# A change to a kernel

A Trainium2 kernel in Tile. Each change is traced through the code before it is run; then its result is given, and at the end why.

## The inputs

From the reference program:

~~~python
D_MODEL = 1024
BATCH = 1
SEQ = 1024
DEPTH = 2
N_A = DEPTH // 2
N_B = DEPTH - N_A
A_HEADS = 8
A_QK_DIM = D_MODEL // 2 // A_HEADS
A_V_DIM = D_MODEL // A_HEADS
A_QK_W = A_HEADS * A_QK_DIM
A_V_W = A_HEADS * A_V_DIM
A_IN_WIDTH = 2 * A_QK_W + A_V_W + 2 * A_HEADS + A_V_W
A_CHUNK = 128
B_HEADS = 8
B_Q_LORA = 384
B_KV_LORA = 256
B_NOPE = 128
B_ROPE = 64
B_V = 128
B_QBLOCK = 128
ROPE_THETA = 10000.0
D_FF = 4 * D_MODEL
EPS = 1e-6
kernel_name = "yoco_mlstm_mla_sandwich_adaln"
~~~

The reference program's inputs, by name, type and shape:

~~~text
x: float32 [1, 1024, 1024]
c: float32 [1, 1024]
positions: int32 [1, 1024]
ada_w: float32 [2, 1024, 6144]
ada_b: float32 [2, 6144]
norm_g: float32 [2, 4, 1024]
a_w_in: float32 [1, 1024, 3088]
a_gate_b: float32 [1, 2, 8]
a_head_g: float32 [1, 8, 128]
a_w_out: float32 [1, 1024, 1024]
kv_ada_w: float32 [1024, 2048]
kv_ada_b: float32 [2048]
kv_norm_g: float32 [1024]
kv_w_a: float32 [1024, 320]
kv_latent_g: float32 [256]
kv_w_b: float32 [256, 2048]
b_w_q_a: float32 [1, 1024, 384]
b_q_latent_g: float32 [1, 384]
b_w_q_b: float32 [1, 384, 1536]
b_w_out: float32 [1, 1024, 1024]
mlp_w1: float32 [2, 1024, 4096]
mlp_w2: float32 [2, 4096, 1024]
~~~

## The kernel

This version passes the check below. Parts that the changes do not touch are left out, as marked.

~~~python
from contextlib import ExitStack, nullcontext
from itertools import count, cycle
import concourse.bass as bass
import concourse.tile as tile
from concourse import mybir
from concourse.masks import make_identity
from concourse._compat import with_exitstack
F32 = mybir.dt.float32
F32R = mybir.dt.float32r
BF16 = mybir.dt.bfloat16
I32 = mybir.dt.int32
AF = mybir.ActivationFunctionType
ALU = mybir.AluOpType
AX = mybir.AxisListType
P = 128
D = 1024
S = 1024
H = 512
KD = D // P
NH = 8
DFF = 4096
EPS = 1e-6
VE = 130
PI = 3.141592653589793
K4 = 24
HD = 8
WS = 8
RAW = 4
TMP = 3
TMC = 6
PRIO = 300
TWO_PI_PARTS = (
    6.3125,
    -0.029296875,
    -1.7881393432617188e-05,
    6.332993507385254e-08,
    2.4374458007514477e-10,
    -6.608047442568932e-13,
    2.463307335887066e-16,
)
def drain(*gens):
    for g in gens:
        for _ in g:
            pass
def twice(g):
    for _ in g:
        yield
        yield
def weave_n(main, fill, per):
    acc = 0.0
    for v in main:
        acc += per
        while acc >= 1.0:
            acc -= 1.0
            next(fill, None)
        yield v
def weave(main, fill, per):
    acc = 0.0
    for _ in main:
        acc += per
        while acc >= 1.0:
            acc -= 1.0
            next(fill, None)
        yield
    yield from fill
@with_exitstack
def kernel_body(
    ctx: ExitStack,
    tc: tile.TileContext,
    x: bass.AP,
    c: bass.AP,
    positions: bass.AP,
    ada_w: bass.AP,
    ada_b: bass.AP,
    norm_g: bass.AP,
    a_w_in: bass.AP,
    a_gate_b: bass.AP,
    a_head_g: bass.AP,
    a_w_out: bass.AP,
    kv_ada_w: bass.AP,
    kv_ada_b: bass.AP,
    kv_norm_g: bass.AP,
    kv_w_a: bass.AP,
    kv_latent_g: bass.AP,
    kv_w_b: bass.AP,
    b_w_q_a: bass.AP,
    b_q_latent_g: bass.AP,
    b_w_q_b: bass.AP,
    b_w_out: bass.AP,
    mlp_w1: bass.AP,
    mlp_w2: bass.AP,
    inv_freq: bass.AP,
    out: bass.AP,
):
    nc = tc.nc
    sb = ctx.enter_context(tc.tile_pool(name="sb", bufs=1))
    pp = ctx.enter_context(tc.tile_pool(name="pp", bufs=1, space=bass.MemoryType.PSUM))
    dr = ctx.enter_context(tc.tile_pool(name="dr", bufs=1, space=bass.MemoryType.DRAM))
    uid = count()
    ts = lambda i, n: slice(i * n, (i + 1) * n)
    def k4(dt=F32):
        t = sb.tile([P, 1024], dt, tag="k4", bufs=K4, name=f"k4_{next(uid)}")
        return t
    def k4v(dt=F32, b=512):
        return k4(dt).rearrange("p (a b) -> p a b", b=b)
    def hd(dt=F32):
        return sb.tile([P, 1024], dt, tag="hd", bufs=HD, name=f"hd_{next(uid)}")
    def hdv(dt=F32, b=512):
        return hd(dt).rearrange("p (a b) -> p a b", b=b)
    def raw(dt=F32):
        return sb.tile([P, 1024], dt, tag="raw", bufs=RAW, name=f"raw_{next(uid)}")
    def tmp(dt=F32):
        return sb.tile([P, 512], dt, tag="tmp", bufs=TMP, name=f"tmp_{next(uid)}")
    def tmc(dt=F32):
        return sb.tile([P, 512], dt, tag="tmc", bufs=TMC, name=f"tmc_{next(uid)}")
    def tma():
        return sb.tile([P, 512], F32, tag="tma", bufs=1, name=f"tma_{next(uid)}")
    def small(n, dt=F32):
        return sb.tile([P, n], dt, tag=f"sm{n}", bufs=6, name=f"sm_{next(uid)}")
# ... lines 120 to 128 left out
        return sb.tile(shape, dt, tag=name, bufs=1, name=name)
# ... lines 130 to 178 left out
    def wsplit(r, n):
        hi = sb.tile([P, 1024], F32R, tag="ws", bufs=WS, name=f"wh_{next(uid)}")
        lo = sb.tile([P, 1024], F32R, tag="ws", bufs=WS, name=f"wl_{next(uid)}")
# ... lines 182 to 247 left out
    nc.scalar.activation(cond, ccol, AF.Exp, scale=-1.0)
# ... lines 249 to 260 left out
    col = lambda i, n: cols[:, i : i + n]
    NG = lambda l, i: col(l * 32 + i * 8, 8)
    AB, KVB, KVG, HG, KVL, QL, GB = 64, 160, 176, 184, 192, 194, 197
# ... lines 264 to 282 left out
    def ada_turn(acc, bias, dst):
# ... lines 284 to 288 left out
        nc.vector.tensor_add(dst, s, bias)
        yield
    late, apart = [False], [False]
    def ada_chunk(w, c0, bias, dst):
# ... lines 293 to 316 left out
        yield from ada_turn(acc, bias, dst)
    def ada_part(l, part):
        for j in (2 * part, 2 * part + 1):
            yield from ada_chunk(
                ada_w[l], j * 512, col(AB + l * 48 + j * 4, 4), ada[:, l, ts(j, 4)]
            )
    def ada_kv(part):
        for j in (2 * part, 2 * part + 1):
            yield from ada_chunk(kv_ada_w, j * 512, col(KVB + j * 4, 4), kvada[:, ts(j, 4)])
# ... lines 326 to 328 left out
    def gain(i, g, scale):
        nc.vector.scalar_tensor_tensor(mods[:, i], scale, 1.0, g, ALU.add, ALU.mult)
# ... lines 331 to 360 left out
    def rsqrt_(y, v, t):
        nc.scalar.activation(t, v, AF.Ln)
        nc.scalar.activation(y, t, AF.Exp, scale=-0.5)
# ... lines 364 to 394 left out
    def split_mod(hi, lo, u, sh):
# ... lines 396 to 398 left out
        else:
            nc.scalar.activation(hi, u, AF.Identity, bias=sh)
# ... lines 401 to 430 left out
    def squares_x0(xt, st):
        junk = sb.tile([P, 1024], F32, tag="ws", bufs=WS, name=f"sq_{next(uid)}")
        for t in range(4):
            nc.scalar.activation(junk, xt[t], AF.Square, accum_out=st[:, t : t + 1])
    def rms_x1(x1):
        st = small(8)
        for g in range(2):
            for t in range(4):
                junk = tmc()
                nc.scalar.activation(
                    junk, x1[g][t], AF.Square, accum_out=st[:, 4 * g + t : 4 * g + t + 1]
# ... lines 442 to 551 left out
    def og0(hf, alloc):
        hf.gs = FH(F32, alloc)
        for k in range(NH):
            pt = proj_fm(w_in, 2064 + k * P, hf.h, one_pm if hf.i and k % 2 else ps)
            g = hf.gs[k]
            nc.scalar.activation(g, pt, AF.Exp, scale=-1.0)
            nc.scalar.activation(g, g, AF.Ln, bias=1.0)
            nc.scalar.activation(g, g, AF.Exp, scale=-1.0)
            yield
    c4 = lambda t: t[0:8].rearrange("p (c t) -> p c t", t=P)
    def gates0(hf):
# ... lines 563 to 565 left out
        nc.vector.tensor_scalar(t1, gp[0:8], col(GB, 1)[0:8], None, ALU.add)
        nc.vector.tensor_copy(t3, gp[32:40])
        nc.vector.tensor_scalar(t2, t3, col(GB + 1, 1)[0:8], None, ALU.add)
# ... lines 569 to 571 left out
        nc.scalar.activation(e, e, AF.Exp, scale=-1.0)
# ... lines 573 to 594 left out
        nc.scalar.activation(wi, wi, AF.Exp)
        nc.vector.tensor_sub(v4(ws_), v4(a), v4(M)[:, :, P - 1 : P].to_broadcast([8, 4, P]))
        nc.scalar.activation(ws_, ws_, AF.Exp)
        nc.vector.tensor_add(enm, b, M)
        nc.scalar.activation(enm, enm, AF.Exp, scale=-1.0)
# ... lines 600 to 618 left out
        return sb.tile(shape, F32, tag=tag, bufs=n, name=f"{tag}_{next(uid)}")
    def intra0(hf):
        hf.PT = []
        hf.dec = const_rot("dec", [P, 4, 4])
        for p_ in range(4):
# ... lines 624 to 626 left out
            for r in range(2):
# ... lines 628 to 635 left out
                for j in range(4):
                    nc.scalar.activation(
                        E[r][:, ts(j, P)], pt[:, ts(j, P)], AF.Exp,
                        bias=hf.gc[:, j, hh : hh + 1],
# ... lines 640 to 657 left out
    def split_o(hf):
        hf.o = Split()
        for b in range(4):
            o, g = hf.PT[b], hf.gs.t[b]
            for i in range(2):
                nc.vector.scalar_tensor_tensor(
                    o[:, i], o[:, i], col(HG + 2 * b + i, 1), g[:, i], ALU.mult, ALU.mult
# ... lines 665 to 801 left out
    class Mlp:
# ... lines 803 to 842 left out
        def second(self, p_, ops):
            def load():
# ... lines 845 to 856 left out
                t = sb.tile([P, 1024], F32R, tag="ws", bufs=WS, name=f"wv_{next(uid)}")
# ... lines 858 to 974 left out
        def up_cols(self, half, y, fs, i, last):
# ... lines 976 to 991 left out
            def load():
# ... lines 993 to 997 left out
                w = [
                    sb.tile([P, 1024], F32R, tag="ws", bufs=WS, name=f"wk_{next(uid)}").rearrange(
# ... lines 1000 to 1072 left out
    def mlp(l, hf, y, sizes, rows=False, wino=False):
# ... lines 1074 to 1094 left out
        def hidden_pair(f, G):
# ... lines 1096 to 1108 left out
            def load_b():
# ... lines 1110 to 1113 left out
                t = sb.tile([P, 1024], F32R, tag="ws", bufs=WS, name=f"wv_{next(uid)}")
# ... lines 1115 to 1165 left out
        started, held = set(), {}
# ... lines 1167 to 1184 left out
                if key not in held:
                    if not last:
                        held.clear()
                    held[key] = [
                        wload([(0, 0, wcols(w2, g * 512, 512, f, 2))], 512) for f in fs[::2]
                    ]
                return held[key]
            def block(pt, ws, t, s=slice(0, 512)):
                for q, f in enumerate(fs):
                    w, (hh, hl) = ws[q // 2], hids[f]
                    mm3(
                        pt, hh[:, ts(t, P)], hl[:, ts(t, P)], w[0][:, q % 2, s], w[1][:, q % 2, s],
                        q == 0, q == G - 1,
                    )
            def one(ws):
                for n, (t, h) in enumerate([(0, 1), (1, 1)] if i == 1 else [(i, 0), (i, 1)]):
                    if n:
                        yield "within"
                    ws_ = ws if i == 1 else ws[h]
                    if (t, h) == (3, 1):
                        for e in range(2):
                            pt, s = pc()[:, :256], ts(e, 256)
                            block(pt, ws_, t, s)
                            accumulate((t, h), y.t[t][:, h, s], pt)
                        return
                    pt = pc()
                    block(pt, ws_, t)
                    accumulate((t, h), y.t[t][:, h], pt)
            def out(ws):
                for t in range(t0, t1):
                    if t % 2 == 0:
                        if t > t0:
                            yield "within"
                        b2 = pm()
                    block(b2[:, t % 2], ws, t)
                    if t % 2:
                        for e in range(2):
                            accumulate((t - 1 + e, g), y.t[t - 1 + e][:, g], b2[:, e])
            return load, one if final else out
        def up_cols(fs, i, last):
            G = len(fs)
            n = KD // G
            def out(w):
                for m in range(i * n, (i + 1) * n):
                    if m % 2 == 0:
                        if m > i * n:
                            yield "within"
                        b2 = pm()
                    pt = b2[:, m % 2]
                    for q, f in enumerate(fs):
                        c_ = ts(m - i * n, P)
                        mm3(pt, w[0][:, q, c_], w[1][:, q, c_], *hids[f], q == 0, q == G - 1)
                    if m % 2:
                        accumulate(m, y.t[m // 2], b2)
            return lambda: wload([(0, 0, wcols(w2, i * n * P, n * P, fs[0], G))], n * P), out
        up = up_rows if rows else up_cols
        steps, prev, f0 = [], [], 0
        for G in sizes:
            fs = list(range(f0, f0 + G))
            f0, done = f0 + G, 0
            for i in range(G):
                if not wino:
                    steps.append(hidden(fs[i]))
                elif i % 2 == 0:
                    pair = hidden_pair(fs[i], G)
                    steps.append(pair[0])
                else:
                    steps.append(pair[1])
                while done * G < ((i + 1) * len(prev) if not wino else (i + 1) // 2 * 2 * len(prev)):
                    steps.append(up(prev, done, False))
                    done += 1
            prev = fs
        steps += [up(prev, i, True) for i in range(len(prev))]
        ready = []
        for n in range(len(steps) + AHEAD):
            if n < len(steps):
                ready.append(steps[n][0]())
            if n >= AHEAD:
                yield from steps[n - AHEAD][1](ready.pop(0))
                yield steps[(n - AHEAD + 1) % len(steps)][1].__name__
    perm = selW[:, 0]
    both, both_perm = selW[:, 1], selW[:, 2]
    def rope_perm():
        for q in range(4):
            s = ts(q, 32)
            nc.vector.tensor_copy(perm[:, s], ident[:, ts(q ^ 1, 32)])
            nc.vector.tensor_add(both[:, s], ident[:, s], ident[:, ts(q ^ 2, 32)])
            nc.vector.tensor_add(both_perm[:, s], ident[:, ts(q ^ 1, 32)], ident[:, ts(q ^ 3, 32)])
    def rope(pt, hf):
        hi, lo, t1 = tmc(F32R), tmc(F32R), tmc()
        split_mod(hi, lo, pt, None)
        nc.vector.tensor_mul(t1, pt, hf.cs[:, 0])
        yield
        p2 = pc()
        nc.tensor.matmul(p2, perm, lo, start=True, stop=False)
        nc.tensor.matmul(p2, perm, hi, start=False, stop=True)
        t2 = tmc()
        nc.vector.tensor_mul(t2, p2, hf.cs[:, 1])
        nc.vector.tensor_add(t1, t1, t2)
        return t1
    def rope_key(u, hf, b):
        hi, lo, t1, t2 = tmc(F32R), tmc(F32R), tmc(), tmc()
        split_mod(hi, lo, u, b)
        yield
        for t, w, i in ((t1, both, 0), (t2, both_perm, 1)):
            p = pc()
            nc.tensor.matmul(p, w, lo, start=True, stop=False)
            nc.tensor.matmul(p, w, hi, start=False, stop=True)
            nc.vector.tensor_mul(t, p, hf.cs[:, i])
        nc.vector.tensor_add(t1, t1, t2)
        return t1
    lw = scratch([6, 2, P, D], "lw")
    lbias = const([P, 6 + 112], F32, "lbias")
    def latent_weights():
        v = wcols(kv_w_a, 256, 64)
        views = [[(0, wcols(kv_w_a, m * P))] for m in range(2)] + [[(0, v), (64, v)]]
        views += [[(0, wcols(b_w_q_a[0], m * P))] for m in range(3)]
        for b, vs in enumerate(views):
            A, sh = (Akv, kvada[:, 0:8]) if b < 3 else (Aq, adac(1, SH1))
            r = [tmc(), tmc()]
            cols_ = lambda t: t.rearrange("p (a b) -> p a b", b=P)
            for c0, v in vs:
                for i in range(2):
                    nc.sync.dma_start(cols_(r[i])[:, :, c0 : c0 + v.shape[2]], v[:, ts(i, 4)])
            yield
            acc = tma()[:, :P]
            of = lambda k: r[k // 4][:, ts(k % 4, P)]
            with paced():
                nc.vector.tensor_scalar(acc, of(0), sh[:, 0:1], None, ALU.mult)
                for k in range(1, KD):
                    nc.vector.scalar_tensor_tensor(
                        acc, of(k), sh[:, k : k + 1], acc, ALU.mult, ALU.add
                    )
            hi = sb.tile([P, 1024], F32R, tag="ws", bufs=WS, name=f"wh_{next(uid)}")
            lo = sb.tile([P, 1024], F32R, tag="ws", bufs=WS, name=f"wl_{next(uid)}")
            for k in range(KD):
                nc.scalar.activation(of(k), of(k), AF.Identity, scale=A[:, k : k + 1])
            for i in range(2):
                nc.scalar.copy(hi[:, ts(i, 512)], r[i])
                nc.vector.tensor_sub(lo[:, ts(i, 512)], r[i], hi[:, ts(i, 512)].bitcast(F32))
            for i, t in enumerate((hi, lo)):
                if b == 2:
                    f = lambda t: t.rearrange("p (a b) -> p a b", b=P)[:, :, ts(i, 64)]
                    nc.gpsimd.dma_start(f(lw[b, 0]), f(t).bitcast(F32))
                else:
                    nc.gpsimd.dma_start(lw[b, i], t.bitcast(F32))
            for _ in range(3 if b == 0 else 2):
                yield "wait"
            pt = pc()
            nc.tensor.transpose(pt[:, :P], acc, ident)
            n = 64 if b == 2 else P
            nc.vector.reduce_sum(lbias[:n, b : b + 1], pt[:n, :P], axis=AX.X)
            if n < P:
                nc.vector.memset(lbias[n:P, b : b + 1], 0.0)
    kkd = scratch([2, P, H], "kkd")
    def latent(hf, behind):
        ready = []
        def load(b):
            with tc.high_priority(PRIO):
                w = []
                for i in range(1 if b == 2 else 2):
                    t = raw(F32R) if i else None
                    if i == 0:
                        t = sb.tile([P, 1024], F32R, tag="ws", bufs=WS, name=f"lw_{next(uid)}")
                    nc.sync.dma_start(t.bitcast(F32), lw[b, i])
                    w.append(t.rearrange("p (a b) -> p a b", b=P))
# ... lines 1351 to 1389 left out
        def based(o, m):
            nc.scalar.activation(o, scaled(o, m), AF.Identity, bias=lb(m))
# ... lines 1392 to 1415 left out
        with paced():
            for m in range(2):
                u = ck[:, m]
                nc.vector.scalar_tensor_tensor(u, u, col(KVL + m, 1), rstd_k, ALU.mult, ALU.mult)
                split_mod(hi[:, m], lo[:, m], u, None)
        hf.ckv = ([hi[:, m] for m in range(2)], [lo[:, m] for m in range(2)])
        yield 2
        rstd = last_of(rs)
        yield 0
        ah, al, b = k4v(F32R), k4v(F32R), k4v(F32R)
        his, los = [ah[:, 0], ah[:, 1], b[:, 0]], [al[:, 0], al[:, 1], b[:, 1]]
        for m in range(3):
            u = cq[m]
            nc.vector.scalar_tensor_tensor(u, u, col(QL + m, 1), rstd, ALU.mult, ALU.mult)
            split_mod(his[m], los[m], u, None)
        hf.cq = (his, los)
        if not hf.i:
            behind()
        yield 1
    SCALE = float((128 + 64) ** -0.5)
    wkvb, wqb = kv_w_b, b_w_q_b[0]
    oT = scratch([D, S], "oT")
    def w_pair_kv(p_):
        return wload([(0, 0, wcols(wkvb, p_ * 512, 512, 0, 2))], 512)
    def w_pair_n(p_):
        b0 = p_ * 384
        return wload(
            [(0, 0, wcols(wqb, b0, P, 0, 3)), (0, P, wcols(wqb, b0 + 192, P, 0, 3))], 256
        )
    def w_pair_r(p_):
        b0 = p_ * 384
        return wload(
            [(0, 0, wcols(wqb, b0 + P, 64, 0, 3)), (0, 64, wcols(wqb, b0 + 320, 64, 0, 3))], P
        )
    def k_half(kn, w, hf):
        for r in range(2):
            pt = ps()
            for k in range(2):
                s = slice(r * 256, r * 256 + P)
                mm3(pt, w[0][:, k, s], w[1][:, k, s], hf.ckv[0][k], hf.ckv[1][k], k == 0, k == 1)
            split_mod(kn[r][0], kn[r][1], pt, None)
    def v_half(w, hf, to):
        vs = []
        hi, lo = to
        for t2 in range(2):
            pt = (ps() if t2 else pc()).rearrange("p (a b) -> p a b", b=256)
            for i in range(2):
                t = t2 * 2 + i
                for k in range(2):
                    mv = lambda a: a[:, k].rearrange("p (r z n) -> p r z n", r=2, z=2)[:, :, 1]
                    mm3(
                        pt[:, i], hf.ckv[0][k][:, ts(t, P)], hf.ckv[1][k][:, ts(t, P)],
                        mv(w[0]), mv(w[1]), k == 0, k == 1,
                    )
            s = ts(t2, 2)
            split_mod(hi[:, s], lo[:, s], pt, None)
        for t in range(4):
            vs.append((hi[:, t], lo[:, t]))
        return vs
    def query_rotary(qr):
        T = k4v(F32R)
        hi = tmp(F32R)
        nc.scalar.copy(hi, qr)
        nc.vector.tensor_copy(T[0:64, 0], hi[0:64].bitcast(F32))
        nc.vector.tensor_copy(T[64:128, 1], hi[64:128].bitcast(F32))
        nc.vector.tensor_sub(T[64:128, 0], qr[0:64], hi[0:64].bitcast(F32))
        nc.vector.tensor_sub(T[0:64, 1], qr[64:128], hi[64:128].bitcast(F32))
        return T
    def score_mm(o2, kk, q, kn, i):
        qn, T = q
        qs = ts(i % 4, P)
        n = (i + 1) * P
        qh, ql, qT = qn[:, 0, qs], qn[:, 1, qs], T[:, qs]
        for g in range((n + 511) // 512):
            w = min(512, n - g * 512)
            o = o2(g)
            ks = slice(g * 512, g * 512 + w)
            kh, kl = kn[0][:, ks], kn[1][:, ks]
            nc.tensor.matmul(o[:, :w], ql, kh, start=True, stop=False)
            nc.tensor.matmul(o[:, :w], qh, kl, start=False, stop=False)
            nc.tensor.matmul(o[:, :w], qT, kk[1][:, ks], start=False, stop=False)
            nc.tensor.matmul(o[:, :w], qT, kk[0][:, ks], start=False, stop=False)
            if g == i // 4:
                nc.tensor.matmul(o[:, ts(i % 4, P)], identb, maskA, start=False, stop=False)
            nc.tensor.matmul(o[:, :w], qh, kh, start=False, stop=True)
    def softmax(f, pr, n):
        m, l = small(1), small(1)
        nc.vector.reduce_max(m, f, axis=AX.X, negate=True)
        nc.vector.tensor_scalar(m, m, SCALE, None, ALU.mult)
        nc.scalar.activation(pr[:, :n], f, AF.Exp, bias=m, scale=SCALE, accum_out=l)
        nc.vector.reciprocal(l, l)
        nc.vector.tensor_scalar(pr[:, :n], pr[:, :n], l, None, ALU.mult)
    def scores(kk, unit):
        (_, q, kn, _), j = unit
        prs = []
        if j < 2:
            st = pm()
            pr = raw().rearrange("p (a b) -> p a b", b=512)
            for e in range(2):
                score_mm(lambda g: st[:, e], kk, q, kn, 2 * j + e)
            for e in range(2):
                n = (2 * j + e + 1) * P
                prompt(softmax)(st[:, e, :n], pr[:, e], n)
                prs.append(pr[:, e])
        else:
            for e in range(2):
                st = pm()
                n = (2 * j + e + 1) * P
                score_mm(lambda g: st[:, g], kk, q, kn, 2 * j + e)
                pr = raw()
                prompt(softmax)(st.rearrange("p a b -> p (a b)")[:, :n], pr, n)
                prs.append(pr)
        return prs
    kd = scratch([NH, 2, P, S], "kd")
    vd = scratch([NH, 2, P, S], "vd")
    qd = scratch([NH, P, 2 * H], "qd")
    td = scratch([4, P, 2 * H], "td")
    flat = lambda t: t.rearrange("p a b -> p (a b)").bitcast(F32)
    def prepare_pair(p_, hf):
        wr, wkv = w_pair_r(p_), w_pair_kv(p_)
        yield 0
        wn, pt = w_pair_n(p_), pc()
        for k in range(3):
            mm3(pt, wr[0][:, k], wr[1][:, k], hf.cq[0][k], hf.cq[1][k], k == 0, k == 2)
        rp = rope(pt, hf)
        next(rp)
        kt = [k4v(F32R) for _ in range(2)]
        kn = [(t[:, 0], t[:, 1]) for t in kt]
        k_half(kn, wkv, hf)
        for r in range(2):
            for i in range(2):
                nc.sync.dma_start(kd[2 * p_ + r, i, :, ts(hf.i, H)], kn[r][i].bitcast(F32))
        yield 1
        vt = [k4v(F32R, 256) for _ in range(2)]
        v = v_half(wkv, hf, vt)
        for r in range(2):
            for i in range(2):
                nc.sync.dma_start(
                    vd[2 * p_ + r, i, :, ts(hf.i, H)].rearrange("p (t e) -> p t e", e=P),
                    vt[i][:, :, ts(r, P)].bitcast(F32),
                )
        qn = []
        for r in range(2):
            t = k4v(F32R)
            pt = pc() if r else ps()
            for k in range(3):
                s = ts(r, P)
                mm3(pt, wn[0][:, k, s], wn[1][:, k, s], hf.cq[0][k], hf.cq[1][k], k == 0, k == 2)
            split_mod(t[:, 0], t[:, 1], pt, None)
            qn.append(t)
        T = query_rotary(last_of(rp))
        if hf.i:
            for r in range(2):
                nc.sync.dma_start(qd[2 * p_ + r], flat(qn[r]))
            nc.sync.dma_start(td[p_], flat(T))
            yield 1
        else:
            yield 2
        vs = [[(h_[:, ts(r, P)], l_[:, ts(r, P)]) for h_, l_ in v] for r in range(2)]
        return [(2 * p_ + r, (qn[r], T[:, r]), kn[r], vs[r]) for r in range(2)]
    def loaded_head(hh, held={}):
        p_, r = hh // 2, hh % 2
        kn = [k4(F32R)[:, :1024] for _ in range(2)]
        for i in range(2):
            nc.sync.dma_start(kn[i].bitcast(F32), kd[hh, i])
        q = k4v(F32R)
        nc.sync.dma_start(flat(q), qd[hh])
        if r == 0:
            held[p_] = k4v(F32R)
            nc.sync.dma_start(flat(held[p_]), td[p_])
        vt = [k4v(F32R, P) for _ in range(2)]
        for i in range(2):
            nc.sync.dma_start(flat(vt[i]), vd[hh, i])
# ... lines 1589 to 1888 left out
    def rows_out(hf, y, B):
# ... lines 1890 to 1898 left out
        for t in range(4):
# ... lines 1900 to 1903 left out
            for g in range(n):
                junk = ps()
                nc.scalar.activation(
                    junk[:, : ends[g + 1] - ends[g]], yf[:, ends[g] : ends[g + 1]], AF.Square,
                    accum_out=st[:, g : g + 1],
# ... lines 1909 to 1911 left out
            with tc.high_priority(PRIO):
# ... lines 1913 to 1918 left out
                nc.scalar.activation(w, s, AF.Ln, bias=c, scale=1.0 / D)
                nc.scalar.activation(r, w, AF.Exp, scale=-0.5)
# ... lines 1921 to 1940 left out
    class Piece:
# ... lines 1942 to 1974 left out
        def turn(self, parts=(SC1, SH1)):
            s = slice(self.k0, self.k0 + self.n)
            for part in parts:
# ... lines 1978 to 1983 left out
                self.sum = nc.vector.tensor_add(
                    adac(0, part)[:, s], pt[:, : self.n], col(AB + part * 8, 8)[:, s]
# ... lines 1986 to 2003 left out
    class Weights:
# ... lines 2005 to 2015 left out
        def hi(self, k):
            if k == 0:
                t = self.t = [
                    sb.tile([P, 1024], F32R, tag="ws", bufs=WS, name=f"w_{next(uid)}")
# ... lines 2020 to 2245 left out
    def post(hf, y, B, src, A, sh, m, waits):
# ... lines 2247 to 2249 left out
        if hf.i:
# ... lines 2251 to 2257 left out
            for k in range(4):
                for j in (k, 4 + k):
                    nc.scalar.activation(y[j], y[j], AF.Identity, scale=A[:, j : j + 1])
# ... lines 2261 to 2293 left out
    def post_second(hf, y, B, src, A, sh, wino=False):
# ... lines 2295 to 2305 left out
        for k in range(KD):
            with paced():
# ... lines 2308 to 2310 left out
                nc.scalar.activation(y[k], y[k], AF.Identity, bias=sh[:, k : k + 1])
# ... lines 2312 to 2372 left out
        at, per, due = "hid", 0, 0
# ... lines 2374 to 2399 left out
    def bg_latent():
        nonlocal Akv, Aq
        yield from bgs
        Akv = gain(4, col(KVG, 8), kvada[:, 8:16])
# ... lines 2404 to 2508 left out
~~~

## The check

Each version is built for the chip and then run in the instruction-level simulator with its race detector on. The run must end, and the outputs must be finite and agree with the reference within bounds. A version can fail by a data race, a semaphore race, a deadlock, NaN or inf, wrong values, a read of memory that it has not written, or a refusal by the build. The simulator fills memory that was never written with NaN and refuses most reads of bytes that still belong to an earlier tile. Tile gives a tile its slot at its first write; tiles of one tag take their slots in the order in which the code first writes them, while other ready work may be reordered; a deadlock over slots is found when the kernel is built.

## Change 1, to the kernel above

~~~diff
--- before.py
+++ after.py
@@ -24,8 +24,8 @@
 PI = 3.141592653589793
 K4 = 24
 HD = 8
-WS = 8
-RAW = 4
+WS = 7
+RAW = 5
 TMP = 3
 TMC = 6
 PRIO = 300
~~~

### Trace

1. Hunk 1, the only one. `WS = 8` becomes `WS = 7`, the slot count of tag "ws" ([P, 1024], 4-byte). `RAW = 4` becomes `RAW = 5`, the slot count of tag "raw" (same shape). No instruction, index, PSUM tag or semaphore is edited.

2. Space. A slot of either tag is 1024 × 4 = 4096 bytes per partition. Before: 8 + 4 = 12 slots, 49152 bytes. After: 7 + 5 = 12 slots, 49152 bytes. The sum is equal, so SBUF does not grow.

3. The raw side. A fifth slot only lets one more tile be written before an earlier one is released. `raw()` takes `bufs=RAW`, and no printed line indexes slots by hand. Closed.

4. The ws side: who holds how many at once? `wsplit` takes `hi` and `lo` from "ws", so each split weight costs two slots. `latent_weights` writes `hi`, `lo` per b: two live, four with an overlapping turn. `latent` takes one ws tile per block and puts the second in `raw(F32R)`. Both fit in 7.

5. `prepare_pair`: `wr, wkv = w_pair_r(p_), w_pair_kv(p_)`, then after `yield 0`, `wn`. That is three pairs, six tiles. `wr` is last read by three `mm3` groups which need nothing of `wn`; `wkv` goes through `k_half` and `v_half`. If a next pair starts early, the seventh and eighth tiles wait for `wr`, whose readers are already issuable. The driver is left out; on the printed lines six fit in 7.

6. `up_rows` inside `mlp`, the last group. `if not last: held.clear()` means that with `last` true nothing is cleared between keys. One entry is `[wload([(0, 0, wcols(w2, g * 512, 512, f, 2))], 512) for f in fs[::2]]`. The step indices come from `up(prev, i, True) for i in range(len(prev))`; the test `(t, h) == (3, 1)` with pairs `[(i, 0), (i, 1)]` needs i = 3, so the last G is 4. Then `fs[::2]` has two members, each 2 × 512 = 1024 columns, one full hi and one full lo. An entry is therefore 4 ws tiles.

7. Are both entries needed together? In `one`, `ws_ = ws if i == 1 else ws[h]`: for i = 2 and i = 3 the load yields both column halves, h = 0 and h = 1. Step i = 1 uses one half for (0, 1) and (1, 1). The `held` dictionary lets later steps read the same tiles again. So the h = 0 tiles (4) are read until (3, 0), and the h = 1 tiles (4) from (0, 1) to (3, 1). Live: 4 + 4 = 8. This equals the old WS and exceeds the new one by one. The key lines (just before `if key not in held`) are left out, but `ws[h]` shows that both halves are used.

8. Trip by trip with 7 slots. Half 0: f pair 0 hi, lo; f pair 1 hi, lo: slots 1 to 4. Half 1: pair 0 hi, lo; pair 1 hi: slots 5 to 7. The eighth, pair 1 lo, needs a release. Half 0's tiles are released only after (3, 0). Half 1's pair-0 tiles are released only after (3, 1), whose group also needs pair 1 lo at q = 2, 3.

9. Could reordering rescue it by running (2, 0) and (3, 0) first? They read only half 0, so SBUF allows it. But each goes through `pt = pc()`, and tiles of one tag are first written in code order. (0, 1) and (1, 1) come first, and each would stop at q = 2 for the missing lo tile, holding its slot. As far as slots go, (2, 0) could finish only with a third pc slot, (2, 1) would then open and stop too, and (3, 0) would need one more. Going by the pc slots alone, the escape needs four at once: three stuck plus (3, 0). The pc definition is left out. PSUM has 8 banks of 2 KiB, as the Trainium skill's PSUM page states; pm spans two banks a tile (`b2[:, e]` of 512), and ps and pc share the rest, so four for pc is improbable. `accumulate` for each row would also have to come out of order.

10. Could it be stale data or a race instead? Tile orders the eighth tile's write after the release of the old slot, so overwriting does not occur; the instruction waits. The wait depends on matmuls behind the stuck ones: the cycle is eighth tile → release of a half-0 tile → (3, 0) → pc slot → (0, 1) → eighth tile.

11. Other ws users: `junk` in `squares_x0`, `Weights.hi`, `wv_` and `wk_` tiles. The `Mlp` counterpart with `wk_` lists is mostly left out; it could stall likewise but is not needed for the finding.

12. Weighing. Space is neutral and the raw change harmless. The final row-wise MLP group keeps eight ws tiles live with seven slots, and the in-order pc tiles likely close the way round. The forecast is a deadlock over slots, found when the kernel is built; the remaining doubt is the unseen pc count and whether `rows` is used.

Verdict before the run: it deadlocks (chance of passing: 8 in 100).

### Result

The version deadlocked.

~~~text
DeadlockException: Deadlock detected!
Tile wl_3708_21117 (needed by I-21119, InstTensorTensor from kernel.py::183) is waiting for a slot of tag 'ws' of pool 'sb' (bufs=7); all of that tag's slots are held by wh_3697_21071, wh_3700_21077, wh_3704_21110, wh_3707_21116, wl_3698_21072, wl_3701_21078, wl_3705_21111.
If the tiles on a line above must be live at the same time, raise bufs= for their tag or give some of them another tag.
  line 2505, in kernel: with _tile.TileContext(nc, schedule_with_timeline_sim=True) as tc:
~~~

## Trying a fix

Steps 6 to 8 found this fault. The waiting `wl_3708_21117` is the eighth tile; the holders are `wh_3697`/`wl_3698`, `wh_3700`/`wl_3701` (half 0) and `wh_3704`/`wl_3705`, `wh_3707` (half 1), with `bufs=7` from `WS = 7`. The added `raw` slot can supply its place.

~~~diff
--- before.py
+++ after.py
@@ -177,7 +177,11 @@
     def paced():
         return tc.issue_after(pace[0]) if pace[0] else nullcontext()
+    lo_in_raw = [False]
     def wsplit(r, n):
         hi = sb.tile([P, 1024], F32R, tag="ws", bufs=WS, name=f"wh_{next(uid)}")
-        lo = sb.tile([P, 1024], F32R, tag="ws", bufs=WS, name=f"wl_{next(uid)}")
+        if lo_in_raw[0]:
+            lo = raw(F32R)
+        else:
+            lo = sb.tile([P, 1024], F32R, tag="ws", bufs=WS, name=f"wl_{next(uid)}")
         nc.scalar.copy(hi[:, :n], r[:, :n])
         i = nc.vector.tensor_sub(lo[:, :n], r[:, :n], hi[:, :n].bitcast(F32))
@@ -1186,7 +1190,9 @@
                     if not last:
                         held.clear()
-                    held[key] = [
-                        wload([(0, 0, wcols(w2, g * 512, 512, f, 2))], 512) for f in fs[::2]
-                    ]
+                    held[key] = []
+                    for f_ in fs[::2]:
+                        lo_in_raw[0] = last and g == 1 and f_ == fs[-2]
+                        held[key].append(wload([(0, 0, wcols(w2, g * 512, 512, f_, 2))], 512))
+                    lo_in_raw[0] = False
                 return held[key]
             def block(pt, ws, t, s=slice(0, 512)):
~~~

The last group now needs seven `ws` tiles and one `raw` tile, so no eighth `ws` slot is awaited. The loan leaves four `raw` slots for the other tiles, the old `RAW`, and twelve slots in all as before. `latent` already takes `raw(F32R)`. The risks are that the left-out `wload` does not call `wsplit` at once, that `g` is not the half, or that another peak of eight was hidden. Chance of passing: 82 in 100.

The patched version passed the check.

The run passes with only the `held` entries of `mlp` able to borrow a `raw` tile, so it places the shortage there. It also bears out what rested on left-out lines: that `wload` reaches `wsplit` while the flag is set, and the reading of `g`. The patch cures the fault and keeps `WS = 7` and `RAW = 5`, but gives up the fifth `raw` slot while the loan lasts. It was not run on a chip.

## Why change 1 failed

The deciding rule is in the message: tiles that must live together need at least as many slots as their number. In the kernel before the change `WS = 8` met that peak exactly, with nothing to spare. Equal bytes do not help, since a free `raw` slot cannot serve a tile of tag "ws" until a line gives that tile the other tag.

On a chip. The build stops while the instructions are being ordered, so no program exists and nothing reaches a chip.

The trace in hindsight. Steps 6 to 8 decided it, and the patched version bears them out: with one lo tile of the group moved to "raw", seven slots are enough.

Step 5 is false where it says "the seventh and eighth tiles wait for `wr`": six tiles in seven slots leave one free, so only the eighth waits.

Step 7 rested on left-out key lines. Step 9's "four for pc is improbable" was a guess about an unprinted count; the deadlock settles that no reordering escaped, though not that pc was the obstacle. The hold-back through pc in steps 10 and 12 shares that doubt. The message names line 183 but not the caller, so the doubt over whether `rows` is used was settled only by the patched version: its `raw` loan can be taken nowhere but in `up_rows` of `mlp`, in the last group of a call. The possible stall of step 11 did not show in that run.

To carry over. When a tag loses slots, even where another tag gains as many bytes, count the tiles of the shrinking tag that must be live together at its peak, hi and lo halves and cached entries included.
